# A change to a kernel

A Trainium2 kernel in raw Bass. Each change is traced through the code before it is run; then its result is given, and at the end why.

## The inputs

From the reference program:

~~~python
D_MODEL = 2048
BATCH = 1
SEQ = 256
DEPTH = 2
MIX_WIDTH = D_MODEL
SWA_WIDTH = MIX_WIDTH // 2
DN_WIDTH = MIX_WIDTH - SWA_WIDTH
HEAD_DIM = 64
N_Q_HEADS = SWA_WIDTH // HEAD_DIM
KV_GROUP = 8
N_KV_HEADS = N_Q_HEADS // KV_GROUP
WINDOW = 128
BLOCK = 128
ROPE_THETA = 10000.0
DN_HEAD_DIM = 128
DN_HEADS = DN_WIDTH // DN_HEAD_DIM
CONV_WIDTH = 4
CHUNK = 64
N_EXPERTS = 16
N_GROUPS = 4
EXPERTS_PER_GROUP = N_EXPERTS // N_GROUPS
TOP_K = 2
D_EXPERT = D_MODEL // 4
ALPHA = (2 * DEPTH) ** 0.25
BETA_INIT = (8 * DEPTH) ** -0.25
LN_EPS = 1e-5
RMS_EPS = 1e-6
SWA_KV_DIM = N_KV_HEADS * HEAD_DIM
DN_QKV_DIM = 3 * DN_WIDTH
PROJ_SIZES = (SWA_WIDTH, SWA_KV_DIM, SWA_KV_DIM, DN_QKV_DIM, DN_WIDTH, DN_HEADS, DN_HEADS)
PROJ_DIM = sum(PROJ_SIZES)
kernel_name = "hymba_swa_sink_gdn_grouped_moe_deepnorm"
_drawn_inputs = setup_inputs
def setup_inputs(seed: int = 0) -> dict:
    key = jax.random.key(seed)
    ks = jax.random.split(key, 20)
    f32 = jnp.float32
    def nrm(k, shape, scale):
        return jax.random.normal(k, shape, f32) * scale
    x = nrm(ks[0], (BATCH, SEQ, D_MODEL), 1.0)
    positions = jnp.broadcast_to(jnp.arange(SEQ, dtype=jnp.int32), (BATCH, SEQ))
    w_in = nrm(ks[1], (DEPTH, D_MODEL, PROJ_DIM), D_MODEL ** -0.5)
    attn_sinks = nrm(ks[2], (DEPTH, N_Q_HEADS), 0.5)
    conv_w = nrm(ks[3], (DEPTH, CONV_WIDTH, DN_QKV_DIM), CONV_WIDTH ** -0.5)
    a_log = jnp.log(jax.random.uniform(ks[4], (DEPTH, DN_HEADS), f32, 1.0, 16.0))
    dt = jnp.exp(jax.random.uniform(ks[5], (DEPTH, DN_HEADS), f32, math.log(1e-3), math.log(1e-1)))
    dt_bias = dt + jnp.log(-jnp.expm1(-dt))
    dn_norm_w = 1.0 + nrm(ks[6], (DEPTH, DN_HEAD_DIM), 0.02)
    w_out = nrm(ks[7], (DEPTH, MIX_WIDTH, D_MODEL), MIX_WIDTH ** -0.5 * BETA_INIT)
    ln1_g = 1.0 + nrm(ks[8], (DEPTH, D_MODEL), 0.02)
    ln1_b = nrm(ks[9], (DEPTH, D_MODEL), 0.02)
    router_w = nrm(ks[10], (D_MODEL, N_EXPERTS), D_MODEL ** -0.5)
    router_bias = nrm(ks[11], (N_EXPERTS,), 0.01)
    w_gate = nrm(ks[12], (DEPTH, N_EXPERTS, D_MODEL, D_EXPERT), D_MODEL ** -0.5)
    w_up = nrm(ks[13], (DEPTH, N_EXPERTS, D_MODEL, D_EXPERT), D_MODEL ** -0.5)
    w_down = nrm(ks[14], (DEPTH, N_EXPERTS, D_EXPERT, D_MODEL), D_EXPERT ** -0.5 * BETA_INIT)
    ln2_g = 1.0 + nrm(ks[15], (DEPTH, D_MODEL), 0.02)
    ln2_b = nrm(ks[16], (DEPTH, D_MODEL), 0.02)
    return {"x": x, "positions": positions, "w_in": w_in, "attn_sinks": attn_sinks,
            "conv_w": conv_w, "a_log": a_log, "dt_bias": dt_bias, "dn_norm_w": dn_norm_w,
            "w_out": w_out, "ln1_g": ln1_g, "ln1_b": ln1_b, "router_w": router_w,
            "router_bias": router_bias, "w_gate": w_gate, "w_up": w_up, "w_down": w_down,
            "ln2_g": ln2_g, "ln2_b": ln2_b}
def setup_inputs(seed=0):
    import zlib
    import numpy as np
    out = dict(_drawn_inputs(seed))
    spreads = {}
    factors = {'attn_sinks': 4.108, 'dn_norm_w': 3.969}
    for name, (base, spread) in spreads.items():
        noise = np.random.default_rng([zlib.crc32(name.encode()), seed]).standard_normal(out[name].shape)
        drawn = base * np.exp(spread * noise) if base else spread * noise
        out[name] = jnp.asarray(drawn.astype(out[name].dtype))
    for name, factor in factors.items():
        out[name] = (out[name] * factor).astype(out[name].dtype)
    return out
~~~

## The kernel

This version passes the check below. Parts that the changes do not touch are left out, as marked.

~~~python
from contextlib import ExitStack
import numpy as np
import concourse.bass as bass
from concourse import mybir
F32 = mybir.dt.float32
F32R = mybir.dt.float32r
I32 = mybir.dt.int32
ACT = mybir.ActivationFunctionType
ALU = mybir.AluOpType
AX = mybir.AxisListType
P = 128
WINDOW = 128
# ... lines 13 to 15 left out
RMS_EPS = 1e-6
N_GROUPS = 4
SLOTS = 64
# ... lines 19 to 22 left out
        self.sem, self.per = sem, per
    def at(self, turn, n):
        return turn * self.per + n
# ... lines 26 to 28 left out
    def do(self, ins):
        self.n += 1
        return ins.then_inc(self.counted.sem, 1)
    def sync(self):
        self.eng.wait_ge(self.counted.sem, self.counted.at(self.turn, self.n))
    def link(self, ins):
        self.do(ins)
        self.sync()
# ... lines 37 to 44 left out
def trunk(nc, x_in, positions, w_in, attn_sinks, conv_w, a_log, dt_bias, dn_norm_w, w_out, ln1_g, ln1_b,
# ... lines 46 to 49 left out
    KC = D // P
    n_q = attn_sinks.shape[1]
    q_dim = n_q * HEAD_DIM
    n_dn = a_log.shape[1]
    dk = dn_norm_w.shape[1]
    dn_dim = n_dn * dk
# ... lines 56 to 64 left out
    ALPHA = float((2 * depth) ** 0.25)
    HALF = n_dn // 2
    PANEL = 512
    PIECE = 4 * PANEL
    assert (T, NT, KC, HALF * P, FC) == (2 * P, 2, 16, PANEL, 4) and n_kv == 2 and dk == P
    off_kv = q_dim
    off_dn = q_dim + 2 * kv_dim
    off_z = off_dn + 3 * dn_dim
    off_ab = off_z + dn_dim
    assert 2 * n_dn == 16 and n_exp == 16
    IN_PANELS = [("q", 0), ("q", PANEL), ("kv", off_kv)]
    IN_PANELS += [("dn", off_dn + which * dn_dim + half * PANEL) for half in range(2) for which in range(3)]
    IN_PANELS += [("z", off_z), ("z", off_z + PANEL)]
    N_IN = len(IN_PANELS)
    N_OUT = D // PANEL
    MIX_PIECES = 4 * (N_IN + N_OUT)
    ORDER = [(i, j) for i in range(N_IN) for j in range(4)]
    ORDER += [(i, j) for i in (N_IN, N_IN + 1) for j in range(2)]
    ORDER += [(i, j) for j in (2, 3) for i in (N_IN, N_IN + 1)]
    ORDER += [(i, j) for i in (N_IN + 2, N_IN + 3) for j in range(4)]
    assert len(ORDER) == MIX_PIECES
# ... lines 86 to 91 stand in the diff
    PAIR_COUNTED = PAIR_PIECES - 2
    assert MIX_PIECES % RING == 0 and PAIR_PIECES == 2 * EXP_SLOTS
    MIX_USES = MIX_PIECES // RING
    LEVELS = P.bit_length() - 1
    N_FLAGS = 3 * n_exp
    AB_AT, TAPS_AT, COLS_AT = T, T + 64, T + 64 + 12 * n_dn
    assert COLS_AT + 2 * depth * KC <= PANEL
    ctx = ExitStack()
    with ctx:
        def sb(name, shape, dt=F32):
            return ctx.enter_context(nc.sbuf_tensor(name, shape, dt))
        def signal(name, per):
            return Signal(ctx.enter_context(nc.semaphore(name)), per)
        ring = sb("ring", [P, RING, PIECE])
        x_nat = sb("x_nat", [P, NT, D])
# ... lines 107 to 113 left out
        probs = region_a[:, 0:6144].rearrange("p (h k) -> p h k", h=n_q)
# ... lines 115 to 119 left out
        blocks = [slice(0, BLK), slice(BLK, P)]
# ... lines 121 to 133 left out
        qkv_t = region_b[:, :].rearrange("p (f w h t) -> p f w h t", f=2, w=3, h=HALF)
# ... lines 135 to 147 left out
        k_t = sb("k_t", [P, n_kv, T])
        v_rot = sb("v_rot", [P, 2 * PANEL])
        rot_a = v_rot[:, 0:PANEL]
        rot_b = v_rot[:, PANEL:2 * PANEL]
        conv_sq = sb("conv_sq", [P, 4 * PANEL])
        conv_y = conv_sq[:, 0:2 * PANEL].rearrange("p (a c) -> p a c", a=2)
        square = conv_sq[:, 2 * PANEL:].rearrange("p (a c) -> p a c", a=2)
        prob_t = sb("prob_t", [P, 4, 3 * P])
        prob_flat = prob_t[:, :, :].rearrange("p a c -> p (a c)")
        xg_half = [region_a[:, 6144:7168], prob_flat[:, 0:1024]]
        w_ab = prob_flat[:, 0:KC * 32].rearrange("p (k n) -> p k n", k=KC)
        ab_part = prob_flat[:, KC * 32:KC * 32 + T]
        logit_part = prob_flat[:, 0:2 * P].rearrange("p (t s) -> p t s", t=NT)
        pick2 = prob_flat[:, 1024:1024 + 2 * P].rearrange("p (t s) -> p t s", t=NT)
# ... lines 162 to 167 stand in the diff
        def state(h):
            return prob_t[:, 2 + h // 2, (h % 2) * P:(h % 2 + 1) * P]
        ident = sb("ident", [P, P])
        tri = sb("tri", [P, P])
        tri_strict = sb("tri_strict", [P, P])
        ones = sb("ones", [P, P])
        level_mask = sb("level_mask", [P, LEVELS - 1, BLK])
        pair_mask = sb("pair_mask", [P, BLK])
        ident_c = sb("ident_c", [P, BLK])
        level_full = region_a[:, 0:LEVELS * P].rearrange("p (v c) -> p v c", v=LEVELS)
        pair_full = region_a[:, LEVELS * P:(LEVELS + 1) * P]
        win_mask = sb("win_mask", [P, 3 * P])
        slot_id = sb("slot_id", [P, P])
        before = sb("before", [P, EPG, EPG])
        flag_exp = sb("flag_exp", [P, N_FLAGS])
        flag_off = sb("flag_off", [P, N_FLAGS])
        extra_id = sb("extra_id", [P, EXTRA])
        iota_i = sb("iota_i", [P, P], I32)
        inv_freq = sb("inv_freq", [P, HEAD_DIM // 2])
        cos_t = sb("cos_t", [P, NT, HEAD_DIM // 2])
        sin_t = sb("sin_t", [P, NT, HEAD_DIM // 2])
        ang = v_rot[:, 0:4 * NT * HEAD_DIM // 2].rearrange("p (a t f) -> p a t f", a=4, t=NT)
        pos_i = sb("pos_i", [P, NT], I32)
        pos_f = sb("pos_f", [P, NT])
# ... lines 192 to 197 stand in the diff
        b_rout = sb("b_rout", [P, n_exp])
        sinks = sb("sinks", [P, n_q])
        a_log_b = sb("a_log_b", [P, n_dn])
        dt_b = sb("dt_b", [P, n_dn])
        dn_w = sb("dn_w", [P, P])
        taps_nat = sb("taps_nat", [4 * 3 * n_dn, P])
        taps = sb("taps", [P, 4 * 3 * n_dn])
        mx = sb("mx", [P, NT, n_q])
        sink_e = sb("sink_e", [P, NT, n_q])
        row_sum = sb("row_sum", [P, NT, n_q])
        gates = sb("gates", [P, 10, NT, n_dn])
        g_nat = sb("g_nat", [P, NT, n_dn])
        beta = sb("beta", [P, NT, n_dn])
        gc = sb("gc", [P, 3, n_dn])
# ... lines 212 to 239 left out
        bank = [ctx.enter_context(nc.psum_tensor(f"bank{i}", [P, PANEL], F32)) for i in range(8)]
        consts = signal("consts", 0)
        pool_steps = signal("pool_steps", 0)
# ... lines 243 to 265 left out
        ab_act = signal("ab_act", 3)
        ab_dve = signal("ab_dve", 2)
        g_ready = signal("g_ready", 1)
        roped = signal("roped", 3)
        tq_done = signal("tq_done", 5)
        tq_read = signal("tq_read", 5)
        score_done = signal("score_done", n_q)
        score_read = signal("score_read", n_q)
        max_ready = signal("max_ready", 1)
        exp_done = signal("exp_done", 1)
        probs_ready = signal("probs_ready", 1)
        pt_done = signal("pt_done", n_q)
        pt_read = signal("pt_read", n_q)
        pv_done = signal("pv_done", n_q)
        pv_read = signal("pv_read", n_q // 2)
# ... lines 281 to 288 stand in the diff
        gc_act = signal("gc_act", 1)
        factors_ready = signal("factors_ready", 1)
        rows_ready = signal("rows_ready", 1)
        rows_turned = signal("rows_turned", 1)
        rows_read = signal("rows_read", 1)
        spread_done = signal("spread_done", 4)
        decay_arg = signal("decay_arg", 4)
        decay_exp = signal("decay_exp", 4)
        pair_done = signal("pair_done", 4)
        pair_read = signal("pair_read", 4)
        kv_done = signal("kv_done", 4)
        kv_read = signal("kv_read", 4)
        lt_done = signal("lt_done", 2 * LEVELS)
        masked_ready = signal("masked_ready", 2 * (LEVELS - 1))
        tlt_done = signal("tlt_done", 2 * (LEVELS - 1))
# ... lines 304 to 320 left out
        shift_ready = signal("shift_ready", 2)
        cols_loaded = signal("cols_loaded", 0)
        cols_read = signal("cols_read", 0)
        final_steps = signal("final_steps", 0)
        final_ready = signal("final_ready", 0)
        acc_ready = signal("acc_ready", 1)
        ln_done = signal("ln_done", 4)
        part_done = signal("part_done", 2)
        part_read = signal("part_read", 2)
        logit_done = signal("logit_done", 1)
        logit_exp = signal("logit_exp", 1)
        member_ready = signal("member_ready", 1)
        rank_done = signal("rank_done", 1)
        route_ready = signal("route_ready", 1)
        route_seen = signal("route_seen", 1)
# ... lines 336 to 342 stand in the diff
        gateup_done = signal("gateup_done", 2)
        scat_put = signal("scat_put", 8)
        scat_added = signal("scat_added", 8)
        scat_ready = signal("scat_ready", 1)
        silu_ready = signal("silu_ready", 1)
        hid_ready = signal("hid_ready", 1)
        hidt_done = signal("hidt_done", 1)
        hidt_read = signal("hidt_read", 1)
        down_done = signal("down_done", 4)
        hi_ready = signal("hi_ready", 4)
        y_ready = signal("y_ready", 4)
        stored = signal("stored", 0)
        w_in_v = w_in.rearrange("l (k p) n -> l p k n", p=P)
        w_out_v = w_out.rearrange("l (k p) n -> l p k n", p=P)
        w_gate_v = w_gate.rearrange("l e (p j k) f -> (l e) p j (k f)", p=P, k=4)
# ... lines 358 to 366 left out
        def _(pool):
# ... lines 368 to 374 left out
            for i in range(HEAD_DIM // 2):
                f = np.float32(1.0) / np.power(np.float32(ROPE_THETA), np.float32(2 * i / HEAD_DIM))
                s.do(pool.memset(inv_freq[:, i:i + 1], float(f)))
# ... lines 378 to 380 left out
            s.do(pool.memset(ones[:, :], 1.0))
            s.do(pool.memset(tri[:, :], 0.0))
            s.do(pool.memset(tri_strict[:, :], 0.0))
            s.do(pool.memset(level_full[:, :, :], 0.0))
            s.do(pool.memset(win_mask[:, :], -1e30))
            s.do(pool.memset(pair_full[:, :], 0.0))
            s.do(pool.memset(sum_groups[:, :], 0.0))
            s.do(pool.memset(sum_ab[:, :], 0.0))
            s.do(pool.memset(before[:, :, :], 0.0))
            s.do(pool.memset(flag_off[:, :], 0.0))
            s.do(pool.memset(gate_rows[:, :, :], 0.0))
            s.do(pool.memset(pairs_f[:, :], 0.0))
            s.do(pool.memset(slot_of[:, :, :], -1.0))
            s.do(pool.memset(gate_of[:, :, :], 0.0))
            s.do(pool.memset(zero[:, :], 0.0))
# ... lines 396 to 401 stand in the diff
            for a in range(4):
                select(sum_groups[:, :], ALU.not_equal, 1.0, -32 * a, [[-1, n_exp]])
                select(sum_ab[:, :], ALU.not_equal, 1.0, -32 * a - 16, [[-1, 2 * n_dn]])
            for j in (0, 2):
                own = win_mask[:, j * P:(j + 1) * P]
                s.link(pool.affine_select(out=own, in_=own, compare_op=ALU.is_gt, fill=0.0, base=0,
                                          pattern=[[1, P]], channel_multiplier=-1))
            select(win_mask[:, P:2 * P], ALU.is_ge, 0.0, 0, [[-1, P]])
            for lev in range(LEVELS - 1):
                b = 1 << lev
                m = level_full[:, lev, :].rearrange("p (n j i) -> p n j i", j=2, i=b)[:, :, 0, :]
                nb = P // (2 * b)
                s.link(pool.memset(m, -1.0))
                s.link(pool.affine_select(out=m, in_=m, compare_op=ALU.is_ge, fill=0.0, base=-b,
# ... lines 416 to 421 left out
            for rows in blocks:
                s.do(pool.tensor_copy(level_mask[rows, :, :], level_full[rows, 0:LEVELS - 1, rows]))
                s.do(pool.tensor_copy(pair_mask[rows, :], pair_full[rows, rows]))
                s.do(pool.tensor_copy(ident_c[rows, :], ident[rows, rows]))
# ... lines 426 to 428 left out
            for tau in range(3):
                s.do(pool.memset(flag_off[:, tau * n_exp:(tau + 1) * n_exp], float(SLOTS * (tau + 1))))
# ... lines 431 to 437 left out
        def _(sp):
# ... lines 439 to 475 left out
            for l in range(depth):
# ... lines 477 to 479 left out
                def row(a):
                    return a[bass.ds(l, 1)].rearrange("a n -> (a n)").partition_broadcast(P)
                for n, (i, j) in enumerate(ORDER):
# ... lines 483 to 491 left out
                    if (i, j) == (0, 3):
# ... lines 493 to 502 left out
                        for dst, src in ((sinks, attn_sinks), (a_log_b, a_log), (dt_b, dt_bias), (dn_w, dn_norm_w)):
                            sp.dma_start(dst[:, :], row(src)).then_inc(small_loaded.sem, 16)
                    if (i, j) == (N_IN + 2, 0):
                        sp.wait_ge(to_done.sem, to_done.at(l, 4))
                        sp.dma_start(ln_par[:, 0, :], row(ln1_g)).then_inc(ln1_loaded.sem, 16)
                        sp.dma_start(ln_par[:, 1, :], row(ln1_b)).then_inc(ln1_loaded.sem, 16)
# ... lines 509 to 522 left out
                sp.dma_start(ln_par[:, 0, :], row(ln2_g)).then_inc(affine_loaded.sem, 16)
                sp.dma_start(ln_par[:, 1, :], row(ln2_b)).then_inc(affine_loaded.sem, 16)
            for t in range(NT):
                for side in range(2):
                    cols = slice(side * D // 2, (side + 1) * D // 2)
# ... lines 528 to 531 left out
        def _(pe):
# ... lines 533 to 540 left out
            for l in range(depth):
# ... lines 542 to 551 left out
                def k_step(i, k, tiles=(0, 1)):
# ... lines 553 to 617 left out
                def panel(i, first=0, end=KC):
                    for k in range(first, end):
                        k_step(i, k)
                for t in range(NT):
                    for k in range(KC):
# ... lines 623 to 625 left out
                        k_step(0, k, (t,))
# ... lines 627 to 629 left out
                panel(1)
                panel(2)
# ... lines 632 to 637 left out
                for g in range(4):
# ... lines 639 to 652 left out
                    if g == 3:
                        panel(3, 0, 2)
# ... lines 655 to 657 left out
                panel(3, 2, 4)
# ... lines 659 to 661 left out
                    .then_inc(tq_done.sem, 1)
                panel(3, 4)
                pe.wait_ge(tq_read.sem, tq_read.at(l, 5))
                pe.wait_ge(ab_dve.sem, ab_dve.at(l, 2))
                for h in range(0, n_q, 2):
                    kv = h // (n_q // n_kv)
                    if h >= 4:
                        pe.wait_ge(score_read.sem, score_read.at(l, h - 2))
                    pair = [(bank[4 + (h + r) % 4], slice(r * HEAD_DIM, (r + 1) * HEAD_DIM)) for r in range(2)]
                    for b, rows in pair:
                        pe.matmul(b[:, 0:P], q_t[rows, h // 2, 0:P], k_t[rows, kv, 0:P], start=True, stop=True)
                    for b, rows in pair:
                        pe.matmul(b[:, P:3 * P], q_t[rows, h // 2, P:T], k_t[rows, kv, :], start=True, stop=True)\
                            .then_inc(score_done.sem, 1)
# ... lines 676 to 691 stand in the diff
                owing = list(range(4, KC))
                for i in range(n_q // 2 + 1):
                    for h in (2 * i, 2 * i + 1) if 2 * i < n_q else ():
                        if h >= 2:
                            pe.wait_ge(pt_read.sem, pt_read.at(l, h - 1))
                        for j in range(3):
                            m = pe.transpose(bank[4 + h % 2][:, j * P:(j + 1) * P],
                                             probs[:, h, j * P:(j + 1) * P], ident[:, :])
                        m.then_inc(pt_done.sem, 1)
                    if i:
                        hh = 2 * i - 2
                        kv = hh // (n_q // n_kv)
                        vs = slice(kv * HEAD_DIM, (kv + 1) * HEAD_DIM)
                        pe.wait_ge(pt_read.sem, pt_read.at(l, hh + 2))
                        if hh >= 4:
                            pe.wait_ge(pv_read.sem, pv_read.at(l, hh // 2 - 1))
                        pair = [(bank[6 + hh // 2 % 2][r * HEAD_DIM:(r + 1) * HEAD_DIM, 0:T], prob_t[:, (hh + r) % 4, :])
                                for r in range(2)]
                        for o, pt in pair:
                            pe.matmul(o[:, 0:P], v_nat[:, 0, vs], pt[:, 0:P], start=True, stop=True)
                        for o, pt in pair:
                            pe.matmul(o[:, P:T], v_nat[:, 0, vs], pt[:, P:2 * P], start=True, stop=False)
                        for o, pt in pair:
                            pe.matmul(o[:, P:T], v_nat[:, 1, vs], pt[:, 2 * P:3 * P], start=False, stop=True)\
                                .then_inc(pv_done.sem, 1)
                    for _ in range(2 if i < 3 else 1):
# ... lines 718 to 728 stand in the diff
                pe.matmul(bank[4][:, 2 * n_dn:3 * n_dn], ones[:, :], g_nat[:, 0, :], start=True, stop=True)\
                    .then_inc(gc_done.sem, 1)
                panel(8)
# ... lines 732 to 740 stand in the diff
                def meanwhile(n):
                    for _ in range(min(n, len(left))):
                        i, k, t = left.pop(0)
                        k_step(i, k, (t,))
                last_quarters = [(i, k) for i in (11, 12) for k in range(12, KC)]
                def turn_out(half):
                    for t in range(NT):
                        n = 2 * half + t
                        if n == 1:
                            meanwhile(5)
                        if n == 3:
                            meanwhile(len(left))
                            for i, k in last_quarters[:-1]:
                                k_step(i, k, (0,))
                        pe.wait_ge(dn_out.sem, dn_out.at(l, n + 1))
                        transposes(0, lambda j: o_nat[:, t, (half * HALF + j) * P:(half * HALF + j + 1) * P],
                                   bank[4 + t]).then_inc(to_done.sem, 1)
                for half in range(2):
                    q_h, k_h, v_h = (qkv_t[:, half, w] for w in range(3))
                    pe.wait_ge(normed.sem, normed.at(l, 4 * half + 4))
                    pe.wait_ge(silu_done.sem, silu_done.at(l, 6 * half + 6))
                    for t in range(NT):
                        n = 2 * half + t
# ... lines 764 to 770 stand in the diff
                            meanwhile(1)
                            pe.wait_ge(o_ready.sem, o_ready.at(l, 1))
                            pe.wait_ge(to_read.sem, to_read.at(l, 2))
                        for kind in range(2):
                            for hh in range(2):
                                at = ((kind * NT + t) * 2 + half) * 2 + hh
                                for row_of in range(2):
                                    lo = 64 * row_of
                                    m = pe.matmul(bank[4 + row_of][:, kind * T + hh * P:kind * T + (hh + 1) * P],
                                                  ident[lo:lo + 16, lo + at:lo + at + 1].to_broadcast([16, P]),
                                                  gate_rows_t[lo:lo + 16, :], start=True, stop=True)
                        m.then_inc(spread_done.sem, 1)
                        for h in range(HALF):
                            pe.matmul(bank[6][:, h * P:(h + 1) * P], k_h[:, h, tok], k_h[:, h, tok],
                                      start=True, stop=True)
# ... lines 786 to 797 left out
                    def in_quarters(out_of, lhs_of, rhs_of):
                        for h in range(HALF):
                            for swap in range(2):
                                for t in range(NT):
                                    rows = blocks[(t + swap) % 2]
                                    m = pe.matmul(out_of(t, h)[rows, :], lhs_of(t, h, rows), rhs_of(t, h, rows),
                                                  start=True, stop=True)
                        return m
                    def off(h, of=0):
                        return slice(of + h * BLK, of + (h + 1) * BLK)
                    for lev in range(LEVELS - 1):
# ... lines 809 to 811 left out
                        in_quarters(lambda t, h: bank[4 + 2 * t][:, off(h)],
                                    lambda t, h, rows: l_t[rows, t, h, rows],
                                    lambda t, h, rows: inv_c[rows, t, h, :] if lev else ident[rows, rows])\
                            .then_inc(lt_done.sem, 1)
                        meanwhile(1 if lev else 2)
                        if lev:
                            pe.wait_ge(masked_ready.sem, masked_ready.at(l, n_tlt + lev))
                            pe.sem_inc(blocks_seen.sem, 1)
                            in_quarters(lambda t, h: bank[5 + 2 * t][:, off(h)],
                                        lambda t, h, rows: invt_c[rows, t, h, :],
                                        lambda t, h, rows: masked[rows, t, h, :])
                            in_quarters(lambda t, h: bank[5 + 2 * t][:, off(h, T)],
                                        lambda t, h, rows: masked[rows, t, h, :],
                                        lambda t, h, rows: invt_c[rows, t, h, :]).then_inc(tlt_done.sem, 1)
# ... lines 826 to 873 left out
                for i, k in last_quarters:
                    if (i, k) == (12, 12):
                        k_step(12, KC - 1, (0,))
                    k_step(i, k, (1,))
                panel(13)
# ... lines 879 to 906 left out
                pe.matmul(bank[5][:, n_exp:2 * n_exp], ones[:, :], member[:, 0, :], start=False, stop=True)
                pe.matmul(bank[5][:, 2 * n_exp:3 * n_exp], ones[:, :], member[:, 0, :], start=True, stop=False)
                pe.matmul(bank[5][:, 2 * n_exp:3 * n_exp], ones[:, :], member[:, 1, :], start=False, stop=True)\
# ... lines 910 to 932 left out
                def pair_turn(q, last):
# ... lines 934 to 938 left out
                    for w in range(2):
                        for j in range(4):
# ... lines 941 to 945 left out
                            for kk in range(4):
                                k = 4 * j + kk
                                for e in range(2):
                                    rows = slice(e * SLOTS, (e + 1) * SLOTS)
                                    m = pe.matmul(bank[2 + w][rows, :],
                                                  xg_half[k // 8][:, k % 8 * P + rows.start:k % 8 * P + rows.stop],
# ... lines 952 to 973 left out
                    for f in range(FC):
# ... lines 975 to 977 left out
                        for c in DOWN_ORDER:
                            if f == 0:
                                pe.wait_ge(scat_added.sem, scat_added.at(q + l, c + 1 if c else 7))
                            for e in range(2):
                                rows = slice(e * SLOTS, (e + 1) * SLOTS)
                                m = pe.matmul(bank[4 + c][rows, :], hid_t[:, f, rows],
# ... lines 984 to 1003 left out
        def _(act):
            act.wait_ge(consts.sem, 1)
            def take_x(layer, t):
                for g in (4 * t, 4 * t + 1):
# ... lines 1008 to 1012 left out
                    else:
                        for j in range(4):
                            c = g % 4 * 4 + j
                            m = act.activation(xT[:, c, t * P:(t + 1) * P], src[:, j * P:(j + 1) * P], ACT.Identity,
                                               scale=ln2_cols[:, 0, layer - 1, c:c + 1],
                                               bias=ln2_cols[:, 1, layer - 1, c:c + 1])
# ... lines 1019 to 1024 left out
            for l in range(depth):
# ... lines 1026 to 1039 left out
                act.activation(gates[:, 1], gates[:, 0], ACT.Exp, scale=-1.0).then_inc(ab_act.sem, 1)
                s.do(act.activation(gates[:, 7, 0], a_log_b[:, :], ACT.Exp))
                act.activation(gates[:, 8], gates[:, 9], ACT.Exp, scale=-1.0).then_inc(ab_act.sem, 1)
                act.wait_ge(ab_dve.sem, ab_dve.at(l, 2))
                act.activation(gates[:, 3], gates[:, 2], ACT.Ln).then_inc(ab_act.sem, 1)
                for g in range(4):
                    t, c = g // 2, 4 * (g % 2)
                    act.wait_ge(tq_done.sem, tq_done.at(l, g + 1))
                    act.activation(q_t[:, c:c + 4, t * P:(t + 1) * P],
                                   bank[5 + g % 3][:, :].rearrange("p (c t) -> p c t", c=4), ACT.Copy)\
                        .then_inc(tq_read.sem, 1)
                act.wait_ge(tq_done.sem, tq_done.at(l, 5))
                act.activation(k_t[:, :, :].rearrange("p v t -> p (v t)"), bank[6][:, :], ACT.Copy)\
                    .then_inc(tq_read.sem, 1)
                def silu(n):
                    p, b = n // 2, n % 2
                    half, w = p // 3, p % 3
                    act.wait_ge(conv_ready.sem, conv_ready.at(l, n + 1))
                    act.activation(qkv_t[:, half, w, 2 * b:2 * b + 2, :].rearrange("p h t -> p (h t)"),
# ... lines 1059 to 1083 stand in the diff
                for h in range(n_q):
                    act.activation(probs[:, h, 0:P], probs[:, h, 0:P], ACT.Exp, bias=mx[:, 0, h:h + 1],
                                   accum_out=row_sum[:, 0, h:h + 1])
                    act.activation(probs[:, h, P:3 * P], probs[:, h, P:3 * P], ACT.Exp, bias=mx[:, 1, h:h + 1],
                                   accum_out=row_sum[:, 1, h:h + 1])
                act.activation(sink_e[:, :, :], sink_e[:, :, :], ACT.Exp).then_inc(exp_done.sem, 1)
                for n in range(2, 6):
                    silu(n)
                for h in range(n_q):
                    act.wait_ge(pt_done.sem, pt_done.at(l, h + 1))
                    if h >= 4:
                        act.wait_ge(pv_done.sem, pv_done.at(l, h - 3))
                    act.activation(prob_t[:, h % 4, :], bank[4 + h % 2][:, 0:3 * P], ACT.Copy)\
                        .then_inc(pt_read.sem, 1)
                norms(0)
# ... lines 1099 to 1102 left out
                act.wait_ge(gc_dve.sem, gc_dve.at(l, 1))
                act.activation(gfac[:, 0:2, :], gfac[:, 0:2, :], ACT.Exp).then_inc(gc_act.sem, 1)
                act.wait_ge(rows_turned.sem, rows_turned.at(l, 1))
                act.activation(gate_rows_t[:, :], bank[7][:, 0:P], ACT.Copy).then_inc(rows_read.sem, 1)
# ... lines 1107 to 1115 left out
                def rms_root(half, t):
                    act.wait_ge(rms_arg.sem, rms_arg.at(l, 2 * half + t + 1))
                    act.activation(rms[:, 1], rms[:, 0], ACT.Sqrt, bias=eps_dn[:, 1:2], scale=1.0 / dk)\
# ... lines 1119 to 1147 left out
                for t in range(NT):
                    act.wait_ge(var_ready.sem, var_ready.at(l, t + 1))
                    act.activation(ln_s[:, 0, t:t + 1], mean_var[:, t, 1:2], ACT.Sqrt, bias=eps_dn[:, 2:3])\
# ... lines 1151 to 1160 left out
                act.activation(r[:, 0].rearrange("p t e -> p (t e)"), bank[5][:, 64:64 + NT * n_exp],
                               ACT.Exp, scale=-1.0)\
# ... lines 1163 to 1167 left out
                for t in range(NT):
                    m = act.activation(acc[:, t, :].rearrange("p (q c) -> p q c", c=KC),
                                       x_nat[:, t, :].rearrange("p (c q) -> p q c", c=KC), ACT.Copy, scale=ALPHA)
# ... lines 1171 to 1180 left out
                def pair_turn(q, last):
# ... lines 1182 to 1187 left out
                    for e in range(2):
                        rows = slice(e * SLOTS, (e + 1) * SLOTS)
                        act.activation(slot_gate[rows, :], bank[0][rows, NT * P + e:NT * P + e + 1], ACT.Copy)
                    act.activation(scat_rows[:, :], bank[0][:, 0:NT * P], ACT.Copy).then_inc(scat_ready.sem, 1)
                    act.wait_ge(scat_ready.sem, q + (l + 2))
                    for n, c in enumerate(DOWN_ORDER):
                        act.wait_ge(down_done.sem, q * 4 + (n + 1))
                        act.activation(y_hi[:, c * PANEL:(c + 1) * PANEL], bank[4 + c][:, :], ACT.Copy,
                                       scale=slot_gate[:, 0:1]).then_inc(hi_ready.sem, 1)
# ... lines 1197 to 1203 left out
                for t in range(NT):
                    act.wait_ge(var_ready.sem, var_ready.at(l, 2 + t + 1))
                    act.activation(ln_s[:, 0, t:t + 1], mean_var[:, t, 1:2], ACT.Sqrt, bias=eps_dn[:, 2:3])\
                        .then_inc(ln_sqrt.sem, 1)
                    act.wait_ge(shift_ready.sem, shift_ready.at(l, t + 1))
                    for side in range(2):
                        cols = slice(side * D // 2, (side + 1) * D // 2)
                        act.activation(x_nat[:, t, cols], acc[:, t, cols], ACT.Identity, scale=ln_s[:, 1, t:t + 1],
                                       bias=ln_s[:, 2, t:t + 1]).then_inc(layer_open.sem, 1)
# ... lines 1213 to 1216 left out
        def _(dve):
# ... lines 1218 to 1235 left out
            for l in range(depth):
                s = Steps(dve, dve_steps, l)
# ... lines 1238 to 1242 left out
                if l == 0:
# ... lines 1244 to 1250 left out
                    for j, shift in ((1, 0.0), (2, 0.25)):
# ... lines 1252 to 1257 left out
                        if j == 2:
                            once.link(ts(ang[:, j], ang[:, j], float(np.pi / 2), None, ALU.add))
# ... lines 1260 to 1273 left out
                def rope(ps, t, heads, out_ap):
                    v = ps.rearrange("p (h r d) -> p h r d", h=heads, r=2)
                    n = heads * HEAD_DIM
                    a = rot_a[:, 0:n].rearrange("p (h d) -> p h d", h=2 * heads)
                    b = rot_b[:, 0:n].rearrange("p (h d) -> p h d", h=2 * heads)
# ... lines 1279 to 1282 left out
                    a2 = rot_a[:, 0:n].rearrange("p (h r d) -> p h r d", h=heads, r=2)
                    b2 = rot_b[:, 0:n].rearrange("p (h r d) -> p h r d", h=heads, r=2)
# ... lines 1285 to 1329 left out
                s.do(dve.reciprocal(beta[:, :, :], gates[:, 8]))
# ... lines 1331 to 1334 left out
                s.do(dve.reciprocal(gates[:, 2], gates[:, 2]))
# ... lines 1336 to 1340 left out
                def conv(p):
                    half, w = p // 3, p % 3
                    i = 3 + p
                    for b in range(2):
# ... lines 1345 to 1350 left out
                        for tap in range(4):
                            back = 3 - tap
                            for c in range(2):
                                w_c = taps[:, tap * 3 * n_dn + chunk + c:tap * 3 * n_dn + chunk + c + 1]
                                o = conv_y[:, n % 2, c * T:(c + 1) * T]
                                src = ps[:, c * T:(c + 1) * T]
                                if tap == 0:
                                    w_c = taps[:, 3 * 3 * n_dn + chunk + c:3 * 3 * n_dn + chunk + c + 1]
                                    s.do(ts(o, src, w_c, None, ALU.mult))
                                else:
                                    back = tap
                                    w_c = taps[:, (3 - tap) * 3 * n_dn + chunk + c:(3 - tap) * 3 * n_dn + chunk + c + 1]
                                    s.do(stt(out=o[:, back:T], in0=src[:, 0:T - back], scalar=w_c,
                                             in1=o[:, back:T], op0=ALU.mult, op1=ALU.add))
                            s.sync()
# ... lines 1366 to 1379 stand in the diff
                    stt(out=probs[:, h, :], in0=bank[4 + h % 4][:, 0:3 * P], scalar=HEAD_DIM ** -0.5,
                        in1=win_mask[:, :], op0=ALU.mult, op1=ALU.add).then_inc(score_read.sem, 1)
                dve.wait_ge(score_read.sem, score_read.at(l, n_q))
                s.do(dve.tensor_reduce(mx[:, 0, :], probs[:, :, 0:P], AX.X, ALU.max))
                s.do(dve.tensor_reduce(mx[:, 1, :], probs[:, :, P:3 * P], AX.X, ALU.max))
                s.sync()
                s.link(tt(mx[:, :, :], mx[:, :, :], bc(sinks[:, :], 1, NT), ALU.max))
                s.do(tt(sink_e[:, :, :], bc(sinks[:, :], 1, NT), mx[:, :, :], ALU.subtract))
                ts(mx[:, :, :], mx[:, :, :], -1.0, None, ALU.mult).then_inc(max_ready.sem, 1)
                conv(1)
                dve.wait_ge(exp_done.sem, exp_done.at(l, 1))
                s.link(tt(row_sum[:, :, :], row_sum[:, :, :], sink_e[:, :, :], ALU.add))
                s.link(dve.reciprocal(row_sum[:, :, :], row_sum[:, :, :]))
                s.do(tt(probs[:, :, 0:P], probs[:, :, 0:P], bc(row_sum[:, 0, :], 2, P), ALU.mult))
                tt(probs[:, :, P:3 * P], probs[:, :, P:3 * P], bc(row_sum[:, 1, :], 2, 2 * P), ALU.mult)\
                    .then_inc(probs_ready.sem, 1)
                conv(2)
                for j in range(n_q // 2):
                    dve.wait_ge(pv_done.sem, pv_done.at(l, 2 * j + 2))
                    dve.tensor_copy(mixT[:, j, :], bank[6 + j % 2][:, 0:T]).then_inc(pv_read.sem, 1)
# ... lines 1400 to 1405 left out
                tt(gfac[:, 0, :], gc[:, 2, :], gc[:, 0, :], ALU.subtract).then_inc(gc_dve.sem, 1)
# ... lines 1407 to 1421 left out
                for half in range(2):
                    if half == 0:
                        dve.wait_ge(pt_done.sem, pt_done.at(l, n_q))
# ... lines 1425 to 1457 left out
                    for t in range(NT):
                        for rows in blocks:
                            s.do(tt(invt_c[rows, t], l_t[rows, t, :, rows], bc(pair_mask[rows, :], 1, HALF), ALU.mult))
# ... lines 1461 to 1470 left out
                    for lev in range(1, LEVELS - 1):
# ... lines 1472 to 1479 left out
                        for t in range(NT):
# ... lines 1481 to 1483 left out
                            else:
                                for rows in blocks:
                                    s.do(tt(inv_t[rows, t, :, rows], delta[rows], invt_c[rows, t], ALU.add))
# ... lines 1487 to 1500 left out
                    def head_norm(t):
# ... lines 1502 to 1506 left out
                        s.link(dve.reciprocal(rms[:, 2], rms[:, 1]))
# ... lines 1508 to 1531 left out
                def layer_norm(t):
# ... lines 1533 to 1537 left out
                    s.link(dve.reciprocal(ln_s[:, 1, t:t + 1], ln_s[:, 0, t:t + 1]))
                    for side in range(2):
                        cols = slice(side * D // 2, (side + 1) * D // 2)
                        half = slice(side * KC // 2, (side + 1) * KC // 2)
# ... lines 1542 to 1565 left out
                s.link(dve.reciprocal(r[:, 0], r[:, 0]))
# ... lines 1567 to 1589 left out
                s.link(dve.reciprocal(gr[:, 0, :, 1], gr[:, 0, :, 0]))
# ... lines 1591 to 1620 left out
                s.link(ts(pair_n[:, :], n_pairs_f, float(n_exp // 2), None, ALU.add))
                s.link(ts(ext[:, 2, 0:1], n_pairs_f, pairs_f[:, 0:1], float(n_exp // 2), ALU.add, ALU.add))
# ... lines 1623 to 1654 left out
                def pair_turn(pair, q):
# ... lines 1656 to 1660 left out
                    for n, c in enumerate(DOWN_ORDER):
                        dve.wait_ge(hi_ready.sem, q * 4 + (n + 1))
                        cols = slice(c * PANEL, (c + 1) * PANEL)
# ... lines 1664 to 1668 left out
                def shift(t):
                    dve.wait_ge(ln_sqrt.sem, ln_sqrt.at(l, 2 + t + 1))
                    s.link(dve.reciprocal(ln_s[:, 1, t:t + 1], ln_s[:, 0, t:t + 1]))
# ... lines 1672 to 1690 left out
            for t in range(NT):
# ... lines 1692 to 1694 left out
                for side in range(2):
                    cols = slice(side * D // 2, (side + 1) * D // 2)
# ... lines 1697 to 1715 left out
~~~

## The check

Each version is built for the chip and then run in the instruction-level simulator with its race detector on. The run must end, and the outputs must be finite and agree with the reference within bounds. A version can fail by a data race, a semaphore race, a deadlock, NaN or inf, wrong values, a read of memory that it has not written, or a refusal by the build. The simulator fills memory that was never written with NaN and refuses most reads of bytes that still belong to an earlier tile.

## Change 1, to the kernel above

~~~diff
--- before.py
+++ after.py
@@ -86,6 +86,7 @@
     SCATTER_BANKS = [4, 5, 6, 7, 1, 3, 4, 1]
     GATHER_BANKS = [2, 3, 0, 1]
     DOWN_ORDER = [1, 2, 3, 0]
+    NORM_BANKS = [4, 6, 7, 5]
     XT_BANKS = [[0, 2, 5, 6, 1, 3, 4, 7], [2, 3, 6, 7, 0, 1, 2, 3]]
     EXP_SLOTS = 2 * RING
     PAIR_PIECES = 24
@@ -162,6 +163,8 @@
         v_beta = v_rot[:, :].rearrange("p (t h c) -> p t h c", t=NT, h=HALF)
         k_in = conv_y[:, 0, :].rearrange("p (h c) -> p h c", h=HALF)
         k_out = conv_y[:, 1, :].rearrange("p (h c) -> p h c", h=HALF)
+        squares = [square[:, 0, :], square[:, 1, :], rot_a, rot_b]
+        norm_rows = square[:, 0, :]
         v_new = square[:, :, :].rearrange("p t (h c) -> p t h c", h=HALF)
         def w_t(h):
             return prob_t[:, h // 2, (h % 2) * P:(h % 2 + 1) * P]
@@ -192,6 +195,8 @@
         zero = sb("zero", [P, 1])
         exp_zero = sb("exp_zero", [P, 1])
         eps_dn = sb("eps_dn", [P, 3])
+        norm_scale = sb("norm_scale", [P, 1])
+        norm_eps = sb("norm_eps", [P, 1])
         w_rout = sb("w_rout", [P, KC, 32])
         sum_groups = sb("sum_groups", [P, n_exp])
         sum_ab = sb("sum_ab", [P, 2 * n_dn])
@@ -281,8 +286,10 @@
         conv_ready = signal("conv_ready", 12)
         silu_done = signal("silu_done", 12)
         square_ready = signal("square_ready", 8)
-        ss_done = signal("ss_done", 8)
-        norm_sqrt = signal("norm_sqrt", 8)
+        ss_done = signal("ss_done", 2)
+        norm_sqrt = signal("norm_sqrt", 2)
+        norm_inverted = signal("norm_inverted", 2)
+        norm_spread = signal("norm_spread", 8)
         normed = signal("normed", 8)
         gc_done = signal("gc_done", 1)
         gc_dve = signal("gc_dve", 1)
@@ -336,7 +343,7 @@
         open_seen = signal("open_seen", 1)
         moe_open = signal("moe_open", 1)
         act_steps = signal("act_steps", 5)
-        dve_steps = signal("dve_steps", 366)
+        dve_steps = signal("dve_steps", 358)
         gather_done = signal("gather_done", 4)
         gather_read = signal("gather_read", 4)
         pick2_ready = signal("pick2_ready", 1)
@@ -396,6 +403,11 @@
             s.do(pool.memset(eps_dn[:, 0:1], float(dk * RMS_EPS)))
             s.do(pool.memset(eps_dn[:, 1:2], RMS_EPS))
             s.do(pool.memset(eps_dn[:, 2:3], LN_EPS))
+            s.do(pool.memset(norm_scale[:, :], float(dk)))
+            s.do(pool.memset(norm_eps[:, :], float(dk * RMS_EPS)))
+            s.sync()
+            s.do(pool.memset(norm_scale[P // 2:P, :], 1.0))
+            s.do(pool.memset(norm_eps[P // 2:P, :], RMS_EPS))
             s.sync()
             select(tri[:, :], ALU.is_gt, 1.0, 0, [[-1, P]])
             select(tri_strict[:, :], ALU.is_ge, 1.0, 0, [[-1, P]])
@@ -676,16 +688,24 @@
                     k_step(4, h)
                     k_step(4, h + 1)
                 panel(5)
-                def square_sums(half, i, k):
+                def square_sums(half):
+                    pe.wait_ge(square_ready.sem, square_ready.at(l, 4 * half + 4))
+                    if half:
+                        pe.wait_ge(normed.sem, normed.at(l, 4))
                     for u in range(4):
-                        n = 4 * half + u
-                        if u:
-                            k_step(i, k + u - 1)
-                        pe.wait_ge(square_ready.sem, square_ready.at(l, n + 1))
-                        if u >= 2:
-                            pe.wait_ge(norm_sqrt.sem, norm_sqrt.at(l, n - 1))
-                        pe.matmul(bank[4 + u % 2][:, :], ones[:, :], square[:, n % 2, :], start=True, stop=True)\
-                            .then_inc(ss_done.sem, 1)
+                        m = pe.matmul(bank[5][32 * u:32 * u + 32, :], ones[:, 0:32], squares[u], start=True, stop=True)
+                    m.then_inc(ss_done.sem, 1)
+                def spread_norms(half):
+                    pe.wait_ge(norm_inverted.sem, norm_inverted.at(l, half + 1))
+                    if half == 0:
+                        pe.wait_ge(pv_read.sem, pv_read.at(l, n_q // 2))
+                    else:
+                        pe.wait_ge(gc_dve.sem, gc_dve.at(l, 1))
+                        pe.wait_ge(rows_read.sem, rows_read.at(l, 1))
+                    for u in range(4):
+                        row = slice(32 * u, 32 * u + 1)
+                        pe.matmul(bank[NORM_BANKS[u]][:, :], ones[row, :], norm_rows[row, :], start=True, stop=True)\
+                            .then_inc(norm_spread.sem, 1)
                 pe.wait_ge(score_read.sem, score_read.at(l, n_q))
                 panel(6, 0, 4)
                 pe.wait_ge(probs_ready.sem, probs_ready.at(l, 1))
@@ -718,11 +738,13 @@
                         k_step(6, owing.pop(0))
                 assert not owing
                 pe.wait_ge(pt_read.sem, pt_read.at(l, n_q))
-                panel(7, 0, 2)
-                square_sums(0, 7, 2)
-                panel(7, 5)
+                panel(7, 0, 3)
+                square_sums(0)
+                panel(7, 3, 10)
+                spread_norms(0)
+                panel(7, 10)
                 pe.wait_ge(g_ready.sem, g_ready.at(l, 1))
-                pe.wait_ge(norm_sqrt.sem, norm_sqrt.at(l, 4))
+                pe.wait_ge(normed.sem, normed.at(l, 4))
                 pe.wait_ge(pv_read.sem, pv_read.at(l, n_q // 2))
                 for t in range(NT):
                     pe.matmul(bank[4][:, t * n_dn:(t + 1) * n_dn], tri[:, :], g_nat[:, t, :], start=True, stop=True)
@@ -732,9 +754,11 @@
                 pe.wait_ge(rows_ready.sem, rows_ready.at(l, 1))
                 pe.transpose(bank[7][:, 0:P], gate_rows[:, :, :].rearrange("p r i -> p (r i)"), ident[:, :])\
                     .then_inc(rows_turned.sem, 1)
-                panel(9, 0, 6)
-                square_sums(1, 9, 6)
-                panel(9, 9)
+                panel(9, 0, 7)
+                square_sums(1)
+                panel(9, 7, 11)
+                spread_norms(1)
+                panel(9, 11)
                 left = [(10, k, t) for k in range(KC) for t in range(NT)]
                 left += [(i, k, t) for i in (11, 12) for k in range(8) for t in range(NT)]
                 left += [(i, k, t) for i in (11, 12) for k in range(8, 12) for t in range(NT)]
@@ -764,7 +788,7 @@
                         tok = slice(t * P, (t + 1) * P)
                         if n == 0:
                             pe.wait_ge(rows_read.sem, rows_read.at(l, 1))
-                            pe.wait_ge(norm_sqrt.sem, norm_sqrt.at(l, 8))
+                            pe.wait_ge(normed.sem, normed.at(l, 8))
                         if t == 1 or half == 1:
                             pe.wait_ge(kv_read.sem, kv_read.at(l, n))
                         if t == 0 and half == 1:
@@ -1059,25 +1083,14 @@
                                    conv_y[:, n % 2, :], ACT.Silu).then_inc(silu_done.sem, 1)
                 def norms(half):
                     act.wait_ge(silu_done.sem, silu_done.at(l, 6 * half + 6))
-                    for u in range(6):
-                        n = 4 * half + u
-                        if u < 4:
-                            w, b = u // 2, u % 2
-                            if n >= 2:
-                                act.wait_ge(ss_done.sem, ss_done.at(l, n - 1))
-                            act.activation(square[:, n % 2, :],
-                                           qkv_t[:, half, w, 2 * b:2 * b + 2, :].rearrange("p h t -> p (h t)"),
-                                           ACT.Square).then_inc(square_ready.sem, 1)
-                        if u >= 2:
-                            n = 4 * half + u - 2
-                            w = (u - 2) // 2
-                            act.wait_ge(ss_done.sem, ss_done.at(l, n + 1))
-                            if n >= 2:
-                                act.wait_ge(normed.sem, normed.at(l, n - 1))
-                            act.activation(rot_ab[n % 2], bank[4 + n % 2][:, :], ACT.Sqrt,
-                                           bias=eps_dn[:, w:w + 1], scale=float(dk) if w == 0 else 1.0)\
-                                .then_inc(norm_sqrt.sem, 1)
-                rot_ab = [rot_a[:, :], rot_b[:, :]]
+                    if half:
+                        act.wait_ge(normed.sem, normed.at(l, 4))
+                    for u in range(4):
+                        act.activation(squares[u], qkv_t[:, half, u // 2, u % 2 * 2:u % 2 * 2 + 2, :]
+                                       .rearrange("p h t -> p (h t)"), ACT.Square).then_inc(square_ready.sem, 1)
+                    act.wait_ge(ss_done.sem, ss_done.at(l, half + 1))
+                    act.activation(norm_rows, bank[5][:, :], ACT.Sqrt, bias=norm_eps[:, 0:1], scale=norm_scale[:, 0:1])\
+                        .then_inc(norm_sqrt.sem, 1)
                 silu(0)
                 silu(1)
                 act.wait_ge(max_ready.sem, max_ready.at(l, 1))
@@ -1366,14 +1379,13 @@
                         dve.sem_inc(conv_ready.sem, 1)
                     dve.sem_inc(proj_read.sem, 1)
                 def normalise(half):
+                    dve.wait_ge(norm_sqrt.sem, norm_sqrt.at(l, half + 1))
+                    dve.reciprocal(norm_rows, norm_rows).then_inc(norm_inverted.sem, 1)
                     for u in range(4):
-                        n = 4 * half + u
                         w, b = u // 2, u % 2
-                        dve.wait_ge(norm_sqrt.sem, norm_sqrt.at(l, n + 1))
-                        ra = (rot_a, rot_b)[n % 2]
-                        s.link(dve.reciprocal(ra[:, :], ra[:, :]))
+                        dve.wait_ge(norm_spread.sem, norm_spread.at(l, 4 * half + u + 1))
                         v = qkv_t[:, half, w, 2 * b:2 * b + 2, :].rearrange("p h t -> p (h t)")
-                        tt(v, v, ra[:, :], ALU.mult).then_inc(normed.sem, 1)
+                        tt(v, v, bank[NORM_BANKS[u]][:, :], ALU.mult).then_inc(normed.sem, 1)
                 conv(0)
                 for h in range(n_q):
                     dve.wait_ge(score_done.sem, score_done.at(l, h + 1))
~~~

### Trace

1. The hunks in order.
- `NORM_BANKS = [4, 6, 7, 5]`.
- `squares` = two halves of `square`, `rot_a`, `rot_b`; `norm_rows` aliases `square[:, 0, :]`.
- New `norm_scale`, `norm_eps`, [P, 1] each.
- `ss_done`, `norm_sqrt` go 8 → 2 per layer; new `norm_inverted` (2), `norm_spread` (8).
- `dve_steps` 366 → 358.
- Pool: four memsets and one `s.sync()`.
- PE: `square_sums` writes four quadrants of bank 5; new `spread_norms` writes banks 4, 6, 7, 5.
- PE half 0: new split of `panel(7)`; wait on `normed` 4 replaces `norm_sqrt` 4.
- PE half 1: new split of `panel(9)`; wait on `normed` 8 replaces `norm_sqrt` 8.
- ACT `norms`: four Squares, one Sqrt into `norm_rows`.
- DVE `normalise`: one reciprocal, four multiplies from PSUM.

2. Counts. Old `normalise` had 4 `s.link` per half, 8 per layer; the new one uses no `s`. 366 − 8 = 358 agrees. Per layer: `square_ready` 8, `ss_done` 2, `norm_sqrt` 2, `norm_inverted` 2, `norm_spread` 8, `normed` 8, all equal to the declared `per`. In layer 1, half 1, u = 3, DVE waits `norm_spread` ≥ 8 + 8 = 16, the last increment. Two semaphores are added; the full count is left out. Panel steps: 0-2, 3-9, 10-15 for panel 7 and 0-6, 7-10, 11-15 for panel 9, each k once.

3. Pool memsets. The whole-tile writes of `norm_scale` and `norm_eps` are followed by `s.sync()`, then the writes to partitions 64-127, then the existing `s.sync()`. ACT starts with `act.wait_ge(consts.sem, 1)`; the increment of `consts` is left out.

4. Values. `squares[u]`: u = 0, 1 are q (w = 0), u = 2, 3 are k. `ones[:, 0:32]` as lhsT puts the column sums of `squares[u]` on partitions 32u..32u+31 of bank 5. Partitions 0-63 get scale dk and bias dk·eps, partitions 64-127 get scale 1.0 and bias `RMS_EPS`. The old k bias was `eps_dn[:, 1:2]` = `RMS_EPS`, so both match. Each matmul has `start=True`, clearing bits only in its own quadrant. The Sqrt reads all 128 × 512 of bank 5, all written. The spread for u takes row 32u with K = 1 and broadcasts it over 128 partitions; DVE multiplies `qkv_t[:, half, u // 2, 2b:2b+2]`, the slice squared for that u.

5. Legality. Output starts 0/32/64/96 are column tiles; operands `ones[row, :]` and `norm_rows[row, :]` both start at 32u. The Trainium skill, "TensorE: Matmul & The Clock Gate", gives 0/32/64/96 as the tile positions, though it also mentions an unsupported quadrant 3 in the `xbus_sel` table; the printed code uses starts 0 and 64 only, so position 96 is a small open risk at build. The four spreads are different row tiles and must not share a bank: 4, 6, 7, 5 are distinct. The next PE instruction is `k_step`, whose banks are left out. The DVE `tt` has one PSUM input. N = 512 fits one bank.

6. Bank 5 and bank 4, half 0. Last readers are the ACT `prob_t` copies; PE has `pe.wait_ge(pt_read..., n_q)` before `panel(7, 0, 3)`. Does the u = 3 spread overwrite bank 5 while the Sqrt reads it? `norm_inverted` 1 follows DVE's wait on `norm_sqrt` 1, fired at the Sqrt's completion. Closed. Banks 6 and 7: `pv_read` ≥ 8 covers all eight `mixT` copies. The `gc` matmuls into bank 4 wait `normed` 4; DVE runs its queue in order, so four increments mean all four multiplies completed, which also frees bank 7 for the `gate_rows` transpose.

7. Banks, half 1. `square_sums(1)` writes bank 5 after `normed` 4, the multiply that read bank 5. The spread into bank 7 waits `rows_read` 1. The spread into bank 4 waits `gc_dve` 1, incremented by `tt(gfac[:, 0, :], gc[:, 2, :], gc[:, 0, :], ...)`, which reads `gc` in SBUF; the lines that fill `gc` from bank 4 are left out. `norm_inverted` 2 is also a later DVE completion. The later `bank[4 + row_of]` and `bank[6]` writes wait `normed` 8.

8. `norm_rows` over `squares[0]`. Half 0: Square writes it, PE reads after `square_ready` 4, Sqrt rewrites after `ss_done` 1, which sits on the last of four matmuls; matmuls complete in program order per the same skill page. Reciprocal in place after `norm_sqrt`, PE read after `norm_inverted`. Half 1: can the Square overwrite it before the spreads read it? `act.wait_ge(normed, 4)` follows `norm_spread` 4, so no.

9. `rot_a`, `rot_b` now written by Squares, earlier than the old Sqrt writes. Earlier users: `rope` on DVE and `ang`. ACT has waited `silu_done` 6 behind `conv_ready`, raised by DVE after rope in its program, and `tq_done` behind `roped`. In half 1 the Squares follow `normed` 4, after `ss_done` 1 by the chain sqrt → inverted → spread. `v_beta` aliases `v_rot`: its writers, left out, come after `normalise(1)` if they use spread results; `normed` 8 follows `ss_done` 2. `v_nat`'s definition is left out; `v_rot` served as rope scratch, so it does not hold v.

10. Removed link in `normalise`. The old `s.link` ordered reciprocal before `tt`; now `tt` reads PSUM behind `norm_spread`. Is the read of `v` ordered after the silu write and the Square read? `norm_spread` ← `norm_inverted` ← `norm_sqrt` ← `ss_done` ← `square_ready` 4·half+4 ← `silu_done`. Ordered. The old links also drained DVE for what follows `normalise`; those neighbours are left out.

11. Deadlock, half 0. ACT Squares need silu 0-5, so `conv(2)`, fed by panel 5, issued earlier. PE `square_sums(0)` then waits on ACT only. `spread_norms(0)` needs DVE to reach `normalise(0)` with PE at k = 9 of panel 7. Old code had ACT wait `normed` 1 for its third Sqrt, but PE finished panel 7 needing only `norm_sqrt` 2, so the old order does not prove DVE reaches `normalise(0)` without panel 7 complete. If `conv(4)` or `conv(3)` precedes it: `conv(3)` needs panel 6, done; `conv(4)` needs panel 7, which would cycle. The call site is left out. The old PE wait `norm_sqrt` 4 precedes panel 8 and `gc_done`, so `normalise(0)` precedes both dependants. PE's new wait on `g_ready` follows the spread.

12. Deadlock, half 1. `spread_norms(1)` needs `gc_dve`, `rows_read` (both behind earlier PE work) and `normalise(1)` reached with panel 9 unfinished. Panel 9 is z; the place of ACT's read of it relative to `norms(1)` is left out. ACT's `rows_read` copy is printed before the left-out lines that hold `norms(1)`.

13. Weighing. No printed line shows a certain fault. Open risks, by order met: refusal of tile position 96 at build, a cycle through unseen DVE order, then a race at an unseen neighbour. The riskiest new access is the u = 3 spread into bank 5 together with the half-1 Square over `norm_rows`; `pe.wait_ge(norm_inverted...)` and `act.wait_ge(normed..., 4)` close them. The forecast is a pass.

Verdict before the run: it passes the check (chance of passing: 62 in 100).

### Result

The version passed the check. It also gave the right result on a Trainium2 chip.

## Why change 1 passed

A near version failed with a data race:

~~~text
RaceCondition: Serialization hazard (Pool instruction with Q7 core 4 writing SBUF partitions 64-79 then Pool instruction with Q7 core 0 writing SBUF partitions 64-79): the earlier instruction is Pool instruction #59 and engine Pool is only synchronized with Pool instructions through #41 when the current instruction issues; two Q7 cores both reading, or both writing, the same 16 SBUF partitions at the same time can corrupt data and hang the Pool engine (seen on trn2 hardware). Make the Pool engine wait for the earlier instruction's completion before it issues the current one.
Earlier instruction:
[cut]
~~~

From that version to this one:

~~~diff
--- before.py
+++ after.py
@@ -404,7 +404,9 @@
             s.do(pool.memset(eps_dn[:, 1:2], RMS_EPS))
             s.do(pool.memset(eps_dn[:, 2:3], LN_EPS))
-            for rows, scale in ((slice(0, P // 2), float(dk)), (slice(P // 2, P), 1.0)):
-                s.do(pool.memset(norm_scale[rows, :], scale))
-                s.do(pool.memset(norm_eps[rows, :], scale * RMS_EPS))
+            s.do(pool.memset(norm_scale[:, :], float(dk)))
+            s.do(pool.memset(norm_eps[:, :], float(dk * RMS_EPS)))
+            s.sync()
+            s.do(pool.memset(norm_scale[P // 2:P, :], 1.0))
+            s.do(pool.memset(norm_eps[P // 2:P, :], RMS_EPS))
             s.sync()
             select(tri[:, :], ALU.is_gt, 1.0, 0, [[-1, P]])
~~~

The weak place was the Pool setup of `norm_scale` and `norm_eps`. The near version ran memsets on partitions 64-127 after full-width ones such as `pool.memset(eps_dn[:, 2:3], LN_EPS)`, with only two memsets on partitions 0-63 and no wait between them. The message names the rule: Q7 core 4, then Q7 core 0, writing partitions 64-79, with Pool synchronized only through #41 while the earlier instruction is #59. The pair is likely one of the full-width memsets and `norm_scale[64:128]`; the instruction text is cut. The rule concerns the same 16 partitions, not the same bytes.

The passing version writes both tiles at full width, where the core-to-partition split stays the same as in its neighbours. It then has `s.sync()` before `pool.memset(norm_scale[P // 2:P, :], 1.0)`. The second `s.sync()` precedes the full-width `select(tri...)`. Among themselves the older full-width memsets need no wait, since they write different bytes and their core-to-partition split is the same.

The Trainium skill, "GPSIMD Engine Reference", says consecutive Pool instructions are no barrier between cores. On trn2 this has been seen to corrupt data and hang the engine, as the message says; the near version was not run on a chip.

The trace in hindsight. The forecast held, but the reason it gave missed the real risk. Step 3 quoted both `s.sync()` lines, treated them as plain ordering, and never asked which Q7 core writes partitions 64-79. Step 13 ranked bank 5 and `norm_rows` riskiest. Step 11 has one slip: it calls PE's wait on `g_ready` new, while the diff shows that line unchanged. Steps 7, 9, 10, 11 and 12 rested on left-out lines; step 9's "so it does not hold v" was a guess about `v_nat`. The build accepted tile position 96, no cycle through `normalise` arose, and the race detector found nothing at the unseen neighbours. The chip run gave the right result.

To carry over. When a change adds Pool instructions whose partition range starts at a different partition than that of their Pool neighbours, check for a wait on Pool completion before and after them, even where the tensors differ.
